# A change to a kernel

A Trainium2 kernel in raw Bass. Each change is traced through the code before it is run; then its result is given, and at the end why.

## The inputs

From the reference program:

~~~python
D_MODEL = 2048
BATCH = 1
SEQ = 256
DEPTH = 1
HG_HEADS = 8
HG_KDIM = 128
HG_VDIM = 128
HG_QF = HG_HEADS * HG_KDIM
HG_WIDTH = HG_HEADS * HG_VDIM
HG_CHUNK = 64
AT_HEADS = 16
AT_KV_HEADS = 2
AT_HEAD_DIM = 64
AT_GROUP = AT_HEADS // AT_KV_HEADS
AT_WIDTH = AT_HEADS * AT_HEAD_DIM
AT_KV_WIDTH = AT_KV_HEADS * AT_HEAD_DIM
WINDOW = 128
BLOCK = 128
D_FF = 4 * D_MODEL
EPS = 1e-6
SPLIT_SIZES = (HG_QF, HG_QF, HG_WIDTH, HG_WIDTH, AT_WIDTH, AT_KV_WIDTH, AT_KV_WIDTH, D_MODEL, D_MODEL)
D_IN = sum(SPLIT_SIZES)
N_DIFF_HEADS = 8
DIFF_QK_DIM = 64
DIFF_V_DIM = 2 * DIFF_QK_DIM
N_DSA_HEADS = 8
DSA_HEAD_DIM = 128
N_IDX_HEADS = 16
IDX_DIM = 64
INDEX_TOPK = 256
D_FF_2 = ((8 * D_MODEL // 3 + 255) // 256) * 256
ROPE_THETA = 500000.0
ROPE_FRACTION = 4
Q_BLOCK = 128
ADA_CHUNKS = 6
RMS_EPS = 1e-6
DIFF_Q = N_DIFF_HEADS * 2 * DIFF_QK_DIM
DIFF_K = N_DIFF_HEADS * 2 * DIFF_QK_DIM
DIFF_V = N_DIFF_HEADS * DIFF_V_DIM
DSA_Q = N_DSA_HEADS * DSA_HEAD_DIM
IDX_K = IDX_DIM
def setup_inputs(seed=0):
    out = dict(first_inputs(seed))
    for name, value in second_inputs(seed + 1).items():
        if name != "x":
            out[name + "_2"] = value
    return out
def setup_inputs(seed=0):
    import zlib
    import numpy as np
    out = dict(_drawn_inputs(seed))
    spreads = {}
    factors = {'q_norm': 3.48,
     'k_norm': 3.366,
     'sinks': 6.792,
     'g_attn_pre_2': 3.259,
     'g_attn_post_2': 4.676,
     'g_ffn_pre_2': 3.479,
     'g_ffn_post_2': 4.841,
     'lambda_q1_2': 64.0,
     'lambda_k1_2': 200.0,
     'lambda_q2_2': 4.103,
     'g_diff_sub_2': 5.543}
    for name, (base, spread) in spreads.items():
        noise = np.random.default_rng([zlib.crc32(name.encode()), seed]).standard_normal(out[name].shape)
        drawn = base * np.exp(spread * noise) if base else spread * noise
        out[name] = __import__('jax').numpy.asarray(drawn.astype(out[name].dtype))
    for name, factor in factors.items():
        out[name] = (out[name] * factor).astype(out[name].dtype)
    return out
~~~

## The kernel

This version passes the check below. Parts that the changes do not touch are left out, as marked.

~~~python
from contextlib import ExitStack
import numpy as np
import concourse.bass as bass
from concourse import mybir
F32 = mybir.dt.float32
F32R = mybir.dt.float32r
I32 = mybir.dt.int32
ACT = mybir.ActivationFunctionType
ALU = mybir.AluOpType
AX = mybir.AxisListType
P = 128
T = 256
# ... lines 13 to 18 left out
SC = 3 * P
QT = (slice(0, P), slice(P, SC))
KEYS = (P, T)
Z_HQ, Z_HF, Z_HI, Z_HG, Z_AQ, Z_AK, Z_AV, Z_AK_RAW, Z_MIX = 0, 8, 16, 24, 32, 40, 42, 43, 32
Z_DQ, Z_DK, Z_DV, Z_SQ, Z_SK, Z_SV, Z_IQ, Z_IKW, Z_IK, Z_FF2 = 0, 8, 16, 24, 32, 33, 34, 42, 43, 32
# ... lines 24 to 29 left out
    def __init__(self, before, steps, wide=None):
# ... lines 31 to 74 left out
def build(nc, x, norm_mix, w_in, lb_logits, hg_norm, q_norm, k_norm, sinks, w_hg_out, w_at_out,
# ... lines 76 to 84 left out
    with ctx:
# ... lines 86 to 176 left out
        tok = at("tok", [P, 2, 2, P], F32, 172)
# ... lines 178 to 196 left out
        ps = ctx.enter_context(nc.psum_tensor("ps", [P, 8, 512], F32))
        sems = {}
        def sem(name):
            if name not in sems:
                sems[name] = ctx.enter_context(nc.semaphore(name))
            return sems[name]
# ... lines 203 to 335 left out
        ropes = ([(Z_IQ + 2 * j, 2, 0) for j in range(4)] + [(Z_SK, 1, 1), (Z_IK, 1, 0)]
# ... lines 337 to 342 left out
        def half(m):
            return slice(64 * (m % 2), 64 * (m % 2) + 64)
# ... lines 345 to 361 left out
        def _(pe):
# ... lines 363 to 457 left out
            def pair_sums(ns, b, part=None):
                for n in part or ns:
                    _, kind, row, _ = pair_norms[n]
                    pe.wait_ge(sem("pair_squared"), n + 1)
                    for a in range(2):
                        c = 18 - 2 * (row + a)
                        mm = nc.tensor.matmul(ps[0:20, b, 0:T], sel[:, kind, c:c + 20], psq[:, n % 2, a, :],
                                              start=(n == ns[0] and a == 0), stop=(n == ns[-1] and a == 1))
                    mm.then_inc(sem("pair_summed"), 1)
            def pair_spreads(ns, banks, part=None):
                pe.wait_ge(sem("set_inverted"), PN_SETS.index(ns) + 1)
                for i, n in enumerate(ns):
                    if part is not None and n not in part:
                        continue
                    if i >= len(banks):
                        pe.wait_ge(sem("pair_normed"), n - len(banks) + 1)
                    for a in range(2):
                        c = P * (pair_norms[n][2] + a)
                        mm = nc.tensor.matmul(ps[:, banks[i % len(banks)], a * T:(a + 1) * T],
                                              spread[:, c:c + P], factors[:], start=True, stop=True)
                    mm.then_inc(sem("pair_spread"), 1)
            def first_turn(j):
                pe.wait_ge(sem("x_normed"), 2 * (j // 2) + 2)
                if j >= 4:
                    pe.wait_ge(sem("hs_lo"), 2 * (j - 4) + 2)
                for a in range(2):
                    for t in range(2):
                        mm = nc.tensor.transpose(ps[:, 4 + j % 4, a * T + t * P:a * T + (t + 1) * P],
                                                 xn[:, t, (2 * j + a) * P:(2 * j + a + 1) * P], ident[:])
                mm.then_inc(sem("xn_turned"), 1)
            def first_turn_after(j):
                return lambda: first_turn(j)
            def vectors_turn():
                pe.wait_ge(vectors_loaded, 16 * N_VECTORS)
                pe.wait_ge(sem("hs_lo"), 10)
                nc.tensor.transpose(ps[:, 4, 0:96], rows1[:], ident[0:96, 0:96])
                nc.tensor.transpose(ps[:, 4, P:P + NCOL], rows2[:], ident[0:NCOL, 0:NCOL]
                                    ).then_inc(sem("vectors_turned"), 1)
            pe.wait_ge(sem("ident_loaded"), 32)
            nc.tensor.transpose(ps[:, 3, 0:ND], rows2[0:ND, :], ident[0:ND, 0:ND]).then_inc(sem("vectors_turned"), 1)
            for j in range(4):
                first_turn(j)
            step(0, 0, 0, 0, FULL, from_hs, split=(sem("hs_lo"), 0),
                 after=dict([(h, first_turn_after(4 + h)) for h in range(4)] + [(5, vectors_turn)]))
            pe.wait_ge(sem("hs_lo"), ND)
            pe.wait_ge(sem("cols_ready"), 3)
            step(4, 0, 1, 0, FULL, from_hs)
            def normed_part(k, c0):
                return hs[:, k, c0:c0 + P]
            for s in range(2, 4):
                step(4 * s, 0, s, 0, FULL, from_hs)
            for d in range(2):
                pe.wait_ge(tile_summed, 20 + 4 * d)
                across(d, 16 + 4 * d, 4, 4 * d, normed_part)
            for s in range(6, 10):
                if s < 8:
                    pe.wait_ge(sem("v_ready"), 2 * s - 10)
                step(4 * s, 0, s - 2, 0, FULL, from_hs)
            def query_sums():
                pe.wait_ge(tile_summed, 4 * 9 + 4)
                pair_sums(PN_Q, 4)
            step(40, 0, 8, 0, FULL[:2], from_hs, after={3: query_sums})
            def hg_turn(h):
                e = h % 4
                pe.wait_ge(sem("hg_prepared"), 4 * h + 4)
                if h == 0:
                    pe.wait_ge(sem("pair_normed"), 4)
                else:
                    pe.wait_ge(sem("hg_tok"), h)
                    pe.wait_ge(sem("hg_att"), h)
                for i in range(2):
                    mm = nc.tensor.transpose(ps[:, 4, i * P:(i + 1) * P], ed[:, e, i * P:(i + 1) * P], ident[:])
                mm.then_inc(sem("hg_turned"), 1)
                for i in range(2):
                    mm = nc.tensor.matmul(ps[:, 5, i * P:(i + 1) * P], eb[:, e, i * P:(i + 1) * P],
                                          ea[:, e, i * P:(i + 1) * P], start=True, stop=True)
                mm.then_inc(sem("hg_scored"), 1)
            def hg_states(h):
                pe.wait_ge(sem("hg_tok"), h + 1)
                if h:
# ... lines 538 to 548 stand in the diff
            def hg_out(h):
                pe.wait_ge(sem("hg_att"), h + 1)
                pe.wait_ge(sem("hg_state"), 3 * (h + 1))
                if h:
                    pe.wait_ge(sem("hg_out"), h)
                o = ps[:, 7, 0:T]
                for i in range(2):
                    nc.tensor.matmul(o[:, i * P:(i + 1) * P], z[:, Z_HI + h, i * P:(i + 1) * P], att[:, h % 2, i * P:(i + 1) * P],
                                     start=True, stop=False)
                    for c in range(max(1, 2 * i), 2 * i + 2):
                        mm = nc.tensor.matmul(o[:, 64 * c:64 * c + 64], st[:, h % 2, c - 1, :],
                                              ec[:, h % 4, 64 * c:64 * c + 64], start=False, stop=c == 2 * i + 1)
                mm.then_inc(sem("hg_mixed"), 1)
# ... lines 562 to 567 stand in the diff
                mm.then_inc(sem("keys_doubled"), 1)
            def values_turn():
                pe.wait_ge(sem("hg_out"), 8)
                for kt in range(2):
                    mm = nc.tensor.transpose(ps[:, 7, kt * P:(kt + 1) * P], z[:, Z_AV, kt * P:(kt + 1) * P], ident[:])
                mm.then_inc(sem("v_turned"), 1)
            def swa_scores(u):
                g, heads = unit_heads(u)
                pe.wait_ge(sem("pair_normed"), 9)
                if u:
                    pe.wait_ge(SWA["masked"], 2 * u)
                for j, m in enumerate(heads):
                    for qt in range(2):
                        mm = nc.tensor.matmul(ps[:, 4 + j, QT[qt]],
                                              z[half(m), Z_AQ + 2 * g + m // 2, qt * P:(qt + 1) * P],
                                              z[half(m), Z_AK + g // 2, 0:KEYS[qt]], start=True, stop=True)
                    mm.then_inc(SWA["scored"], 1)
            def swa_turn(u):
                pe.wait_ge(SWA["weighted"], 4 * (u + 1))
                if u:
                    pe.wait_ge(sem("swa_out_lo"), u)
                for j in range(2):
                    for i in range(3):
                        mm = nc.tensor.transpose(ps[:, 6 + j, i * P:(i + 1) * P],
                                                 smw1[:, u % 4, j, i * P:(i + 1) * P], ident[:])
                    mm.then_inc(SWA["turned"], 1)
            def swa_mix(u):
                g, heads = unit_heads(u)
                pe.wait_ge(sem("v_ready"), 5)
                pe.wait_ge(SWA["pt_ready"], 2 * (u + 1))
                for j, m in enumerate(heads):
                    dst = ps[half(m), 6, 0:T]
                    v = vt1[:, :, 64 * (g // 2):64 * (g // 2) + 64]
                    w = pt1[:, 2 * (u % 2) + j, :]
                    nc.tensor.matmul(dst[:, 0:P], v[:, 0, :], w[:, 0:P], start=True, stop=True)
                    nc.tensor.matmul(dst[:, P:T], v[:, 0, :], w[:, P:2 * P], start=True, stop=False)
                    mm = nc.tensor.matmul(dst[:, P:T], v[:, 1, :], w[:, 2 * P:3 * P], start=False, stop=True)
                    mm.then_inc(SWA["mixed"], 1)
            def heads_of_first(n):
                if n == 0:
                    pe.wait_ge(sem("spread_loaded"), 2)
                    pair_spreads(PN_Q, (4, 5, 6, 7))
                h, later = (n - 2) // 2, n % 2
                if later and 1 <= h <= 8:
                    hg_out(h - 1)
                if 0 <= h < 8:
                    if later:
                        hg_states(h)
                    else:
                        hg_turn(h)
                if n == 20:
                    keys_double()
                if n in (21, 22, 23):
                    pair_sums(PN_HG, 5, part=PN_HG[2 * n - 42:2 * n - 40])
                if n == 24:
                    values_turn()
                if n == 25:
                    pe.wait_ge(sem("v_ready"), 5)
                    pair_spreads(PN_HG, (4, 5, 6, 7), part=PN_HG[:4])
                if n == 26:
                    pair_spreads(PN_HG, (4, 5, 6, 7), part=PN_HG[4:])
                if n % 2 == 0 and (n - 28) // 2 in UNITS:
                    swa_scores((n - 28) // 2)
                if n % 2 == 0 and (n - 34) // 2 in UNITS:
                    swa_turn((n - 34) // 2)
                if n % 2 == 1 and (n - 35) // 2 in UNITS:
                    swa_mix((n - 35) // 2)
            def heads_of_first_after(n):
                return lambda: heads_of_first(n)
            for s in range(8):
                if s < 2:
                    pe.wait_ge(tile_summed, 4 * LY.step + 4 + 4 * s)
                else:
                    pe.wait_ge(sem("gate_copied"), 2 * s - 2)
                across(2 + s, LG.panel + 4 * s, 4, (2, 0)[s % 2], normed_part,
                       after={h: heads_of_first_after(8 * s + h) for h in range(8)})
            pe.wait_ge(sem("swa_out_lo"), 8)
            def recurrent_part(k, c0):
                return ohg[:, k, c0:c0 + P]
            def window_part(k, c0):
                return oat[:, k, c0:c0 + P]
            def mixed_turn(q):
                pe.wait_ge(sem("mixture"), 2 * q + 2)
                for i in range(2):
                    for a in range(2):
                        for t in range(2):
                            mm = nc.tensor.transpose(ps[:, (4, 0)[q % 2] + i, a * T + t * P:a * T + (t + 1) * P],
                                                     mixed_rows[:, q % 2, t, (2 * i + a) * P:(2 * i + a + 1) * P],
                                                     ident[:])
                    mm.then_inc(sem("mixed_turned"), 1)
            def mixed_turn_after(q):
                return lambda: mixed_turn(q)
            for q in range(4):
                if q == 1:
                    pe.wait_ge(sem("gate_copied"), 16)
                if q >= 2:
                    pe.wait_ge(sem("hs_lo"), ND * FILL_MIXED + 4 * q - 4)
                p = LY.panel + 4 * q
                across(10 + 2 * q, p, 2, (4, 0)[q % 2], recurrent_part, after={2: mixed_turn_after(q - 1)} if q else {})
                across(11 + 2 * q, p + 2, 2, (6, 2)[q % 2], window_part)
            def mixed_part(k, c0):
                return hs[:, k, c0:c0 + P]
            def out_turn_after(q):
                return lambda: out_turn(q)
            for d in range(4):
                if d in (0, 2):
                    pe.wait_ge(sem("hs_lo"), ND * FILL_MIXED + (12, 16)[d // 2])
                across(18 + d, L4.panel + 4 * d, 4, (4, 6, 0, 2)[d], mixed_part,
                       split=(sem("hs_lo"), ND * FILL_MIXED) if d == 0 else None,
                       after={2: out_turn_after(d - 1) if d else mixed_turn_after(3)})
            def ffn_chunk(c):
                t = LF1.step + 4 * c
                for s in range(4):
                    if s < 2:
                        pe.wait_ge(across_summed, 8 * c + 4 + 4 * s)
                    if (c, s) == (0, 0):
                        pe.wait_ge(sem("hs_lo"), ND * FILL_FFN + 8)
                    if (c, s) == (0, 1):
                        pe.wait_ge(sem("rooted"), 1)
                    step(LF1.panel + 4 * s, 32 * c, t + s, 0, FULL, from_hs,
                         split=(sem("hs_lo"), ND * FILL_FFN) if (c, s) == (0, 0) else None,
                         after={1: out_turn_after(3), 4: factors_across} if (c, s) == (0, 0) else {})
                pe.wait_ge(tile_summed, 4 * (t + 4) + 4)
                for d in range(4):
                    if d == 2:
                        pe.wait_ge(tile_summed, 4 * (t + 4) + 8)
                    across(22 + 4 * c + d, LF1.panel + 32 * c + 16 + 4 * d, 4, (4, 6, 0, 2)[d], ff_part,
                           split=(sem("ff_lo"), 16 * c) if d == 0 else None, apart=4 if (c, d) == (3, 3) else 0)
            for c in range(4):
                ffn_chunk(c)
            rows_turns(0)
            def index_prepare():
                pe.wait_ge(tile_summed, 4 * L8B.step + 8)
                nc.tensor.matmul(ps[:, 7, 0:T], dup[0:64, 0, :], z[0:64, Z_IKW, :], start=True, stop=True
                                 ).then_inc(sem("keys_doubled"), 1)
                for kt in range(2):
                    nc.tensor.transpose(ps[:, 6, kt * P:(kt + 1) * P], z[:, Z_SV, kt * P:(kt + 1) * P], ident[:])
                    mm = nc.tensor.transpose(ps[:, 6, 2 * P + 16 * kt:2 * P + 16 * kt + 16],
                                             z[64:80, Z_IKW, kt * P:(kt + 1) * P], ident[64:80, 64:80])
                mm.then_inc(sem("v_turned"), 1)
            def index_scores(i):
                if i == 0:
                    pe.wait_ge(sem("rope_done"), 6)
# ... lines 711 to 722 stand in the diff
                    pe.wait_ge(sem("rope_done"), 10)
                else:
                    pe.wait_ge(DSA["masked"], 2 * u)
                for j in range(2):
                    for qt in range(2):
                        mm = nc.tensor.matmul(ps[:, 4 + j, QT[qt]], z[:, Z_SQ + 2 * u + j, qt * P:(qt + 1) * P],
                                              z[:, Z_SK, 0:KEYS[qt]], start=True, stop=True)
                    mm.then_inc(DSA["scored"], 1)
            def dsa_turn(u):
                pe.wait_ge(DSA["weighted"], 4 * (u + 1))
                if u:
                    pe.wait_ge(DSA["out_hi"], u)
                for j in range(2):
                    for i in range(3):
                        mm = nc.tensor.transpose(ps[:, 6 + j, i * P:(i + 1) * P],
                                                 smw1[:, u % 4, j, i * P:(i + 1) * P], ident[:])
                    mm.then_inc(DSA["turned"], 1)
            def mix(dst, v, w):
                nc.tensor.matmul(dst[:, 0:P], v[:, 0, :], w[:, 0:P], start=True, stop=True)
                nc.tensor.matmul(dst[:, P:T], v[:, 0, :], w[:, P:2 * P], start=True, stop=False)
                return nc.tensor.matmul(dst[:, P:T], v[:, 1, :], w[:, 2 * P:3 * P], start=False, stop=True)
            def dsa_mix(u):
                pe.wait_ge(DSA["pt_ready"], 2 * (u + 1))
                for j in range(2):
                    mix(ps[:, 6, j * T:(j + 1) * T], vts, pt1[:, 2 * (u % 2) + j, :]).then_inc(DSA["mixed"], 1)
            def diff_scores(u):
                pe.wait_ge(sem("rope_done"), 16 if u < 4 else 18)
                if u:
                    pe.wait_ge(DIFF["masked"], 2 * u)
                for j in range(2):
                    for qt in range(2):
                        mm = nc.tensor.matmul(ps[:, 4 + j, QT[qt]], z[half(j), Z_DQ + u, qt * P:(qt + 1) * P],
                                              z[half(j), Z_DK + u, 0:KEYS[qt]], start=True, stop=True)
                    mm.then_inc(DIFF["scored"], 1)
            def diff_turn(u):
                pe.wait_ge(DIFF["weighted"], 4 * (u + 1))
                if u:
                    pe.wait_ge(DIFF["pt_ready"], u)
                else:
                    pe.wait_ge(DSA["out_hi"], 4)
                for i in range(3):
                    mm = nc.tensor.transpose(ps[:, 6, i * P:(i + 1) * P], smw1[:, u % 4, 0, i * P:(i + 1) * P],
                                             ident[:])
                mm.then_inc(DIFF["turned"], 1)
            def diff_mix(u):
                pe.wait_ge(DIFF["pt_ready"], u + 1)
                pe.wait_ge(sem("v_ready"), 9 if u < 4 else 11)
                if u:
                    pe.wait_ge(DIFF["out_hi"], u)
                mix(ps[:, 7, 0:T], vtd[:, :, u, :], pt1[:, u % 2, :]).then_inc(DIFF["mixed"], 1)
# ... lines 773 to 779 stand in the diff
                if n - 6 in DSA_UNITS:
                    dsa_turn(DSA_UNITS[n - 6])
                if n - 7 in DSA_UNITS:
                    dsa_mix(DSA_UNITS[n - 7])
                if n in DIFF_UNITS:
                    diff_scores(DIFF_UNITS[n])
                if n - 6 in DIFF_UNITS:
                    diff_turn(DIFF_UNITS[n - 6])
                if n - 7 in DIFF_UNITS:
                    diff_mix(DIFF_UNITS[n - 7])
                if n == 94:
                    pe.wait_ge(DIFF["masked"], 16)
                    pair_sums(PN_DIFF, 4, part=PN_DIFF[0:2])
                if n == 97:
                    pair_sums(PN_DIFF, 4, part=PN_DIFF[2:3])
                if n == 98:
                    pair_sums(PN_DIFF, 4, part=PN_DIFF[3:4])
                if n == 100:
                    pe.wait_ge(sem("spread_loaded"), 3)
                    pair_spreads(PN_DIFF, (5, 6, 7, 4))
            pe.wait_ge(across_summed, 36)
            step(L7.panel, 0, L7.step, 0, FULL, from_hs, split=(sem("hs_lo"), ND * FILL_A),
                 after={h: turn_after(0, 3 + h) for h in range(5)})
            step(L7.panel + 4, 0, L7.step + 1, 0, FULL, from_hs)
            step(L7.panel + 8, 0, L7.step + 2, 0, FULL[:2] + [(2 * P, 80)], from_hs)
            def narrow_step(i):
                p = L7N.panel + 4 * i
                if i == 0:
                    pe.wait_ge(tile_summed, 4 * L8B.step + 4)
                for h in range(8):
                    slot = (2 * p + h) % WH_SLOTS
                    pe.wait_ge(wl_ready, 2 * p + h + 9)
                    for n, (c0, m) in enumerate(FULL):
                        if h == 0 and i:
                            pe.wait_ge(sem("proj_copied"), 4 * i - 3 + n)
                        for kk in range(2):
                            k = 2 * h + kk
                            w0 = 512 * kk + c0
                            sums = ps[:, n, 0:T]
                            nc.tensor.matmul(sums, wh[:, slot, w0:w0 + m], hs[:, k, 0:T], start=k == 0, stop=False)
                            nc.tensor.matmul(sums, wl[:, slot, w0:w0 + m], hs[:, k, 0:T], start=False, stop=False)
                            mm = nc.tensor.matmul(sums, wh[:, slot, w0:w0 + m], hs[:, k, T:2 * T], start=False,
                                                  stop=k == ND - 1)
                        if h == 7 and n < 3:
                            mm.then_inc(sem("proj_done"), 1)
                    mm.then_inc(half_used, 1)
                    heads_of_second(2 * (p - L7.panel) + h)
            for i in range(6):
                narrow_step(i)
            def values_part(k, c0):
                return hs[:, k, c0:c0 + P]
            def dsa_part(k, c0):
                return hs[:, k, c0:c0 + P]
            def diff_part(k, c0):
                return hs[:, 8 + k, c0:c0 + P]
            def heads_after(n):
                return lambda: heads_of_second(n)
            for d in range(2):
                pe.wait_ge(sem("proj_copied"), 22 + 2 * d)
                across(38 + d, L7V.panel + 4 * d, 4, 2 * d, values_part,
                       after={h: heads_after(72 + 8 * d + h) for h in range(8)})
            pe.wait_ge(sem("hs_lo"), ND * FILL_ATT + 8)
            for s in range(4):
                if s < 2:
                    pe.wait_ge(sem("v_ready"), 9 + 2 * s)
                else:
                    pe.wait_ge(across_copied, 2 * s - 2)
                across(40 + s, L8A.panel + 2 * s, 2, 2 * (s % 2), dsa_part,
                       after={h: heads_after(88 + 4 * s + h) for h in range(4)})
            for s in range(4):
                if s < 2:
                    pe.wait_ge(across_copied, 6 + 2 * s)
                else:
                    pe.wait_ge(sem("pair_normed"), 13)
                across(44 + s, L8B.panel + 2 * s, 2, 2 * s, diff_part,
                       split=(sem("hs_lo"), ND * FILL_ATT + 8) if s == 0 else None, apart=4 if s == 3 else 0)
            rows_turns(1)
            ff2_lo = sem("ff2_lo")
            for c in range(3):
                up = LF2.panel + 48 * c
# ... lines 860 to 879 left out
        def _(act):
# ... lines 881 to 1097 left out
            def hg_token(h):
                act.wait_ge(sem("hg_turned"), h + 1)
                if h >= 2:
                    act.wait_ge(sem("hg_mixed"), h - 1)
                nc.scalar.activation(tok[:, h % 2, :, :], ps[:, 4, 0:T].rearrange("p (a c) -> p a c", a=2),
# ... lines 1103 to 1105 left out
            def swa_exps(u):
                act.wait_ge(SWA["maxed"], u + 1)
                for j in range(2):
                    for qt in range(2):
                        p = smw1[:, u % 4, j, QT[qt]]
# ... lines 1111 to 1266 left out
            def index_relu(i):
                act.wait_ge(sem("idx_scored"), i + 1)
                if i >= 4:
                    act.wait_ge(sem("idx_added"), 2 * (i - 3))
                nc.scalar.activation(rl[:, i % 4, :], ps[:, 4 + i % 4, 0:SC], ACT.Relu).then_inc(sem("idx_relu"), 1)
            def exps(v, u):
                act.wait_ge(v["maxed"], u + 1)
                for j in range(2):
                    for qt in range(2):
                        p = smw1[:, u % 4, j, QT[qt]]
# ... lines 1277 to 1304 left out
            def heads_of_second(n):
                if n == 25:
                    keys_out(Z_IK, 1, 2, 7)
# ... lines 1308 to 1478 left out
        def _(dve):
# ... lines 1480 to 1701 left out
                    if s == 0 and h < 4:
                        first_low(4 + h)
                    if (s, h) == (1, 0):
                        setup_first()
                    if (s, h) == (1, 2):
                        setup_second()
                    if s == 1 and h in (1, 5):
                        angles(h // 4)
                to_z(0, s, s)
            def two_steps(lay, i, finish):
                for s in range(2):
                    p, t = lay.panel + 4 * s, lay.step + s
                    for h in range(8):
                        feed(2 * p + h + 4, 8 * i)
                    finish(i, s, t)
            two_steps(L1, 1, to_z)
            for n in range(32, 48):
                feed(n + 4, 0)
            def chunked(a):
                return a.rearrange("p h (c t) -> p (h c) t", t=64)
            def hg_shift(lo, n):
                b = slice(lo % 4, lo % 4 + n)
                cb = chunked(cum[:, lo:lo + n, :])
                for dst, at_ in ((ea, 31), (ed, 63)):
                    nc.vector.tensor_tensor(chunked(dst[:, b, :]), cb,
                                            cb[:, :, at_:at_ + 1].to_broadcast([P, 4 * n, 64]),
                                            ALU.subtract).then_inc(sem("hg_shifted"), 1)
            def hg_decay(lo, n, exps):
                b = slice(lo % 4, lo % 4 + n)
                dve.wait_ge(sem("hg_exp"), exps)
                nc.vector.tensor_copy(dl[:, b, :].rearrange("p h c -> p (h c)"), chunked(ec[:, b, :])[:, :, 63]
                                      ).then_inc(sem("hg_decay"), 1)
            def hg_products(h):
                for dst, src in ((ed, Z_HF), (eb, Z_HF), (ea, Z_HQ), (ec, Z_HQ)):
                    if dst is ec:
                        dve.wait_ge(sem("hg_decay"), max(1, h - 2))
                    nc.vector.tensor_tensor(dst[:, h % 4, :], dst[:, h % 4, :], z[:, src + h, :], ALU.mult
                                            ).then_inc(sem("hg_prepared"), 1)
            for s in range(6, 11):
                for h in range(8):
                    if (s, h) == (10, 5):
                        total(8, 0, 0, z[:, Z_AK_RAW, :])
                        total(8, 0, 1, z[:, Z_AV, :], inc=3)
                    feed(8 * s + h + 4, 0)
                    if (s, h) == (6, 3):
                        dve.wait_ge(sem("hg_func"), 1)
                        for j in range(8):
                            f = z[:, Z_HF + j, :]
                            nc.vector.tensor_scalar(f, f, omlb[:, j:j + 1], lbc[:, j:j + 1], ALU.mult, ALU.add
                                                    ).then_inc(sem("hg_forget"), 1)
                    if (s, h) == (7, 2):
                        dve.wait_ge(sem("hg_func"), 3)
                        k8 = z[:, Z_HF:Z_HF + 8, :]
                        nc.vector.tensor_scalar(k8, k8, -1.0, 1.0, ALU.mult, ALU.add).then_inc(sem("hg_key"), 1)
                        dve.wait_ge(sem("masks_loaded"), 48)
                    if s == 7 and h in (3, 4, 5, 6):
                        for j in (2 * h - 6, 2 * h - 5):
                            nc.vector.tensor_tensor_scan(cum[:, j, :], scan1[:], cum[:, j, :], 0.0, ALU.mult, ALU.add
                                                         ).then_inc(sem("hg_cum"), 1)
                    if (s, h) == (7, 7):
                        dve.wait_ge(sem("hg_cum"), 8)
                        hg_shift(0, 4)
                    if (s, h) == (8, 2):
                        nc.vector.memset(att[:], 0.0).then_inc(sem("att_cleared"), 1)
                        hg_decay(0, 4, 4)
                        dve.wait_ge(sem("hg_key"), 1)
                    if s == 8 and h in (3, 4, 5, 6):
                        hg_products(h - 3)
                    if (s, h) == (9, 0):
                        link(nc.vector.memset(factors[:].bitcast(F32), 0.0))
                    if (s, h) == (10, 4):
                        pair_invert(PN_Q)
                if s < 10:
                    for n in range(4):
                        total(s - 2, 0, n, z[:, 4 * s + n, :])
            def hg_mask(h):
                dve.wait_ge(sem("hg_scored"), h + 1)
                if h >= 2:
                    dve.wait_ge(sem("hg_mixed"), h - 1)
                nc.vector.copy_predicated(att[:, h % 2, :], hmask[:], ps[:, 5, 0:T]).then_inc(sem("hg_att"), 1)
# ... lines 1782 to 1788 stand in the diff
                        dve.wait_ge(sem("hg_state"), 3 * h + c)
                        ins = nc.vector.scalar_tensor_tensor(
                            out=st[:, h % 2, c, :], in0=st[:, h % 2, c - 1, :],
                            scalar=dl[:, h % 4, c:c + 1], in1=kv, op0=ALU.mult, op1=ALU.add)
                    ins.then_inc(sem("hg_state"), 1)
            def hg_store(h):
                dve.wait_ge(sem("hg_mixed"), h + 1)
                nc.vector.tensor_copy(z[:, Z_HI + h, :], ps[:, 7, 0:T]).then_inc(sem("hg_out"), 1)
            def swa_mask(u):
                g, heads = unit_heads(u)
                b = u % 4
                if u >= 4:
                    dve.wait_ge(SWA["turned"], 2 * (u - 3))
                for j, m in enumerate(heads):
                    dve.wait_ge(SWA["scored"], 2 * u + j + 1)
                    slope = float(np.float32(2.0) ** np.float32(-8.0 * (4 * g + m + 1) / 16))
                    nc.vector.scalar_tensor_tensor(out=smw1[:, b, j, :], in0=mask[:], scalar=-slope,
                                                   in1=ps[:, 4 + j, 0:SC], op0=ALU.mult, op1=ALU.add
                                                   ).then_inc(SWA["masked"], 1)
                dve.wait_ge(SWA["masked"], 2 * u + 2)
                m3, e3 = (a[:, b, :].rearrange("p (m a) -> p m a", a=2) for a in (mx4, es4))
                for qt in range(2):
                    nc.vector.tensor_reduce(m3[:, :, qt], smw1[:, b, :, QT[qt]], AX.X, ALU.max
                                            ).then_inc(SWA["peaked"], 1)
                dve.wait_ge(SWA["peaked"], 2 * u + 2)
                sk = sink_b[:, 2 * u:2 * u + 2].unsqueeze(2).to_broadcast([P, 2, 2])
                link(nc.vector.tensor_tensor(m3, m3, sk, ALU.max))
                link(nc.vector.tensor_tensor(e3, sk, m3, ALU.subtract))
                nc.vector.tensor_scalar(nmx4[:, b, :], mx4[:, b, :], -1.0, None, ALU.mult).then_inc(SWA["maxed"], 1)
            def swa_weigh(u):
                b = u % 4
                dve.wait_ge(SWA["expd"], 5 * (u + 1))
                link(nc.vector.tensor_tensor(su4[:, b, :], su4[:, b, :], es4[:, b, :], ALU.add))
                link(nc.vector.reciprocal(rs4[:, b, :], su4[:, b, :]))
                for j in range(2):
                    for qt in range(2):
                        p = smw1[:, b, j, QT[qt]]
                        i = 2 * j + qt
                        nc.vector.tensor_scalar(p, p, rs4[:, b, i:i + 1], None, ALU.mult
                                                ).then_inc(SWA["weighted"], 1)
            def swa_low(u):
                dve.wait_ge(SWA["out_hi"], u + 1)
                nc.vector.tensor_tensor(oat[:, u, T:2 * T], ps[:, 6, 0:T], oat[:, u, 0:T], ALU.subtract
                                        ).then_inc(sem("swa_out_lo"), 1)
            def hg_low(tiles):
                for h in tiles:
                    dve.wait_ge(sem("ohg_hi"), h + 1)
                    nc.vector.tensor_tensor(ohg[:, h, T:2 * T], z[:, Z_HI + h, :], ohg[:, h, 0:T], ALU.subtract
                                            ).then_inc(sem("ohg_lo"), 1)
            def heads_of_first(n):
                if n == 0:
                    pair_scale(PN_Q, (4, 5, 6, 7))
                h, later = (n - 2) // 2, n % 2
                if 0 <= h < 8:
                    if later:
                        hg_advance(h)
                    else:
                        if h == 0:
                            dve.wait_ge(sem("att_cleared"), 1)
                        hg_mask(h)
                if later and 1 <= h <= 8:
                    hg_store(h - 1)
                    if h <= 4:
                        hg_shift(h + 3, 1)
                if not later and 3 <= h <= 6:
                    hg_decay(h + 1, 1, 4 * h - 4)
                    hg_products(h + 1)
                if n == 23:
                    pair_invert(PN_HG)
                if n == 25:
                    pair_scale(PN_HG, (4, 5, 6, 7), part=PN_HG[:4])
                if n == 26:
                    pair_scale(PN_HG, (4, 5, 6, 7), part=PN_HG[4:])
                if n == 27:
                    for j in range(4):
                        o = z[:, Z_HI + 2 * j:Z_HI + 2 * j + 2, :]
                        dve.wait_ge(sem("pair_normed"), j + 6)
                        nc.vector.tensor_tensor(o, o, z[:, Z_HG + 2 * j:Z_HG + 2 * j + 2, :], ALU.mult
                                                ).then_inc(sem("hg_gated"), 1)
                if n == 29:
# ... lines 1869 to 1993 left out
            def index_add(i):
                dve.wait_ge(sem("idx_relu"), i + 1)
                for qt in range(2):
                    if i:
                        dve.wait_ge(sem("idx_added"), 2 * i + qt - 1)
                    nc.vector.scalar_tensor_tensor(out=sc[:, QT[qt]], in0=rl[:, i % 4, QT[qt]],
                                                   scalar=iw[:, qt, i:i + 1], in1=sc[:, QT[qt]],
                                                   op0=ALU.mult, op1=ALU.add).then_inc(sem("idx_added"), 1)
            picked = sem("picked")
            def pick(r):
# ... lines 2004 to 2006 left out
                for find in (True, False):
                    for qt in range(2):
                        if n >= 2:
                            dve.wait_ge(picked, n - 1)
                        if find:
                            ins = nc.vector.max(m8[:, qt, :], sc[:, QT[qt]])
                        else:
                            ins = nc.vector.match_replace(sc[:, QT[qt]], m8[:, qt, :], sc[:, QT[qt]], TAKEN)
# ... lines 2015 to 2021 left out
            def mask_and_max(v, u, scale, add):
# ... lines 2023 to 2029 left out
                for qt in range(2):
                    nc.vector.tensor_reduce(m3[:, :, qt], smw1[:, b, :, QT[qt]], AX.X, ALU.max
# ... lines 2032 to 2034 left out
            def dsa_weigh(u):
# ... lines 2036 to 2038 left out
                for j in range(2):
                    for qt in range(2):
                        p = smw1[:, b, j, QT[qt]]
# ... lines 2042 to 2049 left out
            def diff_weigh(u):
# ... lines 2051 to 2054 left out
                for qt in range(2):
                    p2 = smw1[:, b, 1, QT[qt]]
                    nc.vector.tensor_scalar(p2, p2, rs4[:, b, 2 + qt:3 + qt], None, ALU.mult
                                            ).then_inc(DIFF["weighted"], 1)
                for qt in range(2):
                    p1, p2 = smw1[:, b, 0, QT[qt]], smw1[:, b, 1, QT[qt]]
# ... lines 2061 to 2106 left out
            for s in range(3):
# ... lines 2108 to 2112 left out
                if s < 2:
                    for n in range(4):
                        total(L7.step + s, 0, n, z[:, Z_IQ + 4 * s + n, :])
# ... lines 2116 to 2228 left out
def constants():
# ... lines 2230 to 2244 left out
    dist = np.concatenate([(qt * P + p)[:, None] - np.arange(KEYS[qt])[None, :] for qt in range(2)], axis=1)
# ... lines 2246 to 2276 left out
~~~

## The check

Each version is built for the chip and then run in the instruction-level simulator with its race detector on. The run must end, and the outputs must be finite and agree with the reference within bounds. A version can fail by a data race, a semaphore race, a deadlock, NaN or inf, wrong values, a read of memory that it has not written, or a refusal by the build. The simulator fills memory that was never written with NaN and refuses most reads of bytes that still belong to an earlier tile.

## Change 1, to the kernel above

~~~diff
--- before.py
+++ after.py
@@ -538,11 +538,10 @@
                     pe.wait_ge(sem("hg_state"), 3 * h)
                 else:
                     pe.wait_ge(sem("v_ready"), 4)
-                for c in (0, 2, 1):
+                for c in (0, 1, 2):
                     r = half(c)
-                    if c == 1:
-                        pe.wait_ge(sem("hg_kv"), 2 * h + 1)
-                    mm = nc.tensor.matmul(ps[:, 6, c * P:(c + 1) * P], tok[r, h % 2, c // 2, :],
+                    mm = nc.tensor.matmul(ps[:, (6, 4)[c % 2], c * P + c % 2 * P:(c + 1) * P + c % 2 * P],
+                                          tok[r, h % 2, c // 2, :],
                                           z[r, Z_HI + h, c // 2 * P:c // 2 * P + P], start=True, stop=True)
                     if c:
                         mm.then_inc(sem("hg_kv"), 1)
@@ -562,6 +561,7 @@
             def keys_double():
                 pe.wait_ge(sem("masks_loaded"), 48)
                 pe.wait_ge(sem("hg_tok"), 8)
+                pe.wait_ge(sem("hg_state"), 24)
                 for h in range(2):
                     mm = nc.tensor.matmul(ps[:, 4, h * T:(h + 1) * T], dup[:, h, :], z[:, Z_AK_RAW, :],
                                           start=True, stop=True)
@@ -711,12 +711,13 @@
                     pe.wait_ge(sem("v_ready"), 7)
                     pe.wait_ge(sem("keys_ready"), 2)
                 if i >= 4:
-                    pe.wait_ge(sem("idx_relu"), i - 3)
-                for qt in range(2):
-                    mm = nc.tensor.matmul(ps[:, 4 + i % 4, QT[qt]],
-                                          z[half(i), Z_IQ + i // 2, qt * P:(qt + 1) * P],
-                                          z[half(i), Z_IK, 0:KEYS[qt]], start=True, stop=True)
-                mm.then_inc(sem("idx_scored"), 1)
+                    pe.wait_ge(sem("idx_relu"), i - 2)
+                for j in (i, i + 1):
+                    for qt in range(2):
+                        mm = nc.tensor.matmul(ps[:, 4 + j % 4, QT[qt]],
+                                              z[half(j), Z_IQ + j // 2, qt * P:(qt + 1) * P],
+                                              z[half(j), Z_IK, 0:KEYS[qt]], start=True, stop=True)
+                    mm.then_inc(sem("idx_scored"), 1)
             def dsa_scores(u):
                 if u == 0:
                     pe.wait_ge(sem("idx_relu"), 16)
@@ -773,7 +774,7 @@
             def heads_of_second(n):
                 if n == 25:
                     index_prepare()
-                if 33 <= n < 49:
+                if n in range(33, 49, 2):
                     index_scores(n - 33)
                 if n in DSA_UNITS:
                     dsa_scores(DSA_UNITS[n])
@@ -1782,7 +1783,7 @@
             def hg_advance(h):
                 dve.wait_ge(sem("hg_kv"), 2 * h + 2)
                 for c in range(3):
-                    kv = ps[:, 6, c * P:(c + 1) * P]
+                    kv = ps[:, (6, 4)[c % 2], c * P + c % 2 * P:(c + 1) * P + c % 2 * P]
                     if c == 0:
                         ins = nc.vector.tensor_copy(st[:, h % 2, 0, :], kv)
                     else:
~~~

### Trace

1. Hunks in order.
- H1, `hg_states` (PE): order `(0, 2, 1)` becomes `(0, 1, 2)`; the wait `hg_kv >= 2h+1` goes; output becomes `ps[:, (6, 4)[c % 2], c*P + c%2*P : ...]`. Touches banks 4 and 6 and `hg_kv`.
- H2, `keys_double` (PE): adds the wait `hg_state >= 24`.
- H3, `index_scores` (PE): scores j = i and i+1 per call; the wait becomes `idx_relu >= i-2`. Touches banks 4 to 7 and `idx_scored`.
- H4, `heads_of_second` (PE): calls at n = 33, 35, ..., 47.
- H5, `hg_advance` (DVE): `kv` takes the H1 expression.

2. H1 and H5 addresses. c=0: bank 6, columns 0:128, rows `half(0)` = 0:64. c=1: bank 4, columns 256:384, rows 64:128. c=2: bank 6, columns 256:384, rows 0:64. All lie inside 512 columns, and writer and reader use the same expression. The Trainium skill, "PSUM — Partial Sum Buffer", says different row tiles may not write one bank at the same time; the removed wait kept c=1 apart from c=2 in bank 6. Now bank 6 sees only rows 0:64 and c=1 is alone in its bank within this function.

3. `hg_kv` count. `if c:` still gives two increments per head, on c=1 and c=2. `hg_advance` waits for `2h+2`: 2 for h=0, 8 for h=3, 16 for h=7. The same PSUM page states that matmuls complete in program order, so c=2's increment covers c=0 and c=1. No other printed wait uses an odd value.

4. Schedule. With `h, later = (n-2)//2, n%2`, PE runs `hg_turn(h)` at n = 2h+2, and `hg_out(h-1)` then `hg_states(h)` at n = 2h+3. DVE runs `hg_mask(h)` at 2h+2, and `hg_advance(h)` then `hg_store(h-1)` at 2h+3. Users of bank 4 in this stretch: PE transposes into 0:256, ACT `hg_token` reads 0:256, and now PE c=1 writes and DVE reads 256:384. The PSUM page says two engines collide on a bank even at disjoint columns, so each pair needs an order.

5. PE c=1 write of head h against ACT's read in `hg_token(h)`. `hg_states` opens with `pe.wait_ge(sem("hg_tok"), h + 1)`. The increment of `hg_tok` is in left-out lines 1103 to 1105; the existing `hg_turn` wait on `hg_tok >= h` uses it for exactly this bank's reuse. ACT's next read needs `hg_turned >= h+2`, issued later on PE. Against the transposes of `hg_turn(h)`: complete, since `hg_tok` follows `hg_turned`.

6. First trip: did an earlier DVE read of bank 4, columns 256:512, finish? `pair_spreads(PN_Q, (4,5,6,7))` wrote it and `pair_scale` read it; `hg_turn(0)` waits `pair_normed >= 4` before any of this. For h >= 1, the write over the previous kv waits `hg_state >= 3h`, the end of `hg_advance(h-1)`.

7. Can `hg_turn(h+1)` write bank 4 while DVE still reads kv of head h there? Its waits are `hg_prepared >= 4h+8`, `hg_tok >= h+1`, `hg_att >= h+1`. `hg_att >= h+1` comes from `hg_mask(h)` at n = 2h+2, which precedes `hg_advance(h)` at n = 2h+3, so it orders nothing here. `hg_tok` is ACT's and precedes the c=1 write itself.

8. `hg_prepared` by hand. Heads 0 to 3 are prepared at `s == 8 and h in (3, 4, 5, 6)`, giving 16 before n=0. `hg_products(h+1)` for `3 <= h <= 6` runs at even n: head 4 at n=8, head 5 at n=10, head 6 at n=12, head 7 at n=14. `hg_turn(1)` at n=4 needs 8: met long before. `hg_turn(4)` at n=10 needs 20, from DVE n=8, while `hg_advance(3)` is at n=9. `hg_turn(7)` at n=16 needs 32, from n=14, while `hg_advance(6)` is at n=15. On every trip the wait is met ahead of the reading instruction.

9. Other PE waits between `hg_states(h)` and `hg_turn(h+1)`. The first printed wait on `hg_state >= 3(h+1)` is in `hg_out(h)` at n = 2h+5, one slot after `hg_turn(h+1)` at 2h+4. The body of `across` is left out. By analogy with `narrow_step`, each half waits on `wl_ready` for a slot several ahead of which DVE's `feed` runs; its lines are not printed and the order in the DVE loop is not printed either. The printed `feed(8*s+h+4, 0)` runs four halves ahead, so a wait there would name DVE work older than slot n=3. At step edges PE waits `tile_summed` or `gate_copied`. No printed line orders `hg_turn(1)`'s transposes into `ps[:, 4, 0:256]` after the `scalar_tensor_tensor` with `in1=ps[:, 4, 256:384]`.

10. The overlap window. After c=2 raises `hg_kv` to 2, DVE copies c=0, waits `hg_state >= 1`, then reads bank 4. PE meanwhile runs one half of `across` and then the transposes. All 128 partitions are used on both sides, so every quadrant is shared. ACT's `hg_token(1)` then reads bank 4 after `hg_turned >= 2`; its `hg_mixed` wait applies only from h=2 and, at `h-1`, covers `hg_out(h-2)`, so `hg_advance(h-2)` only. That is a second unordered pair, ACT read against DVE read. The bytes are disjoint, so values survive in a simulator that keeps bytes apart, but the bank conflict stands for h = 0 to 6.

11. H2. `keys_double` writes bank 4, columns 0:512, at n=20. `hg_state` reaches 3 x 8 = 24 at `hg_advance(7)`, n=17; `hg_out(7)` at n=19 already waits for 24. The wait is satisfiable, and it protects the last head only.

12. H3 and H4 bank reuse. i = 0, 2, ..., 14; 16 increments of `idx_scored` remain. i=0 writes banks 4 and 5, i=2 banks 6 and 7. i=4 writes j=4, 5 over j=0, 1 and waits `idx_relu >= 2`. i=8 waits 6, covering j=4, 5. i=14 waits 12, covering j=10, 11. Banks 6 and 7 from `index_prepare` are covered by `v_ready >= 7` and `keys_ready >= 2` at i=0.

13. Row tiles in H3: j even uses rows 0:64, j odd rows 64:128, in adjacent but different banks, which meets the rule of step 2. ACT reading bank 4+j%4 while PE writes j+1 touches different banks.

14. Deadlock in H3? PE at n = 33+i needs `index_relu(i-3)`. The earlier code needed `index_relu(i-4)` at that slot and `index_relu(i-3)` one slot later. The ACT call site is left out. `index_relu(i-3)` needs `idx_scored >= i-2`, given at n = 31+i, and `idx_added >= 2(i-6)`; nothing printed makes it depend on later PE work.

15. Weighing. Counts, addresses and the index hunks close on printed lines. The open fault is bank 4: DVE's read of the c=1 kv is unordered against the next head's transposes and ACT's token read, first at head 0 into head 1. It shares a bank rather than bytes, and an unprinted wait in `across` or a detector that flags only overlap in time could let it through. The forecast is a data race by PSUM bank conflict.

Verdict before the run: it fails with a data race (chance of passing: 30 in 100).

### Result

The version failed with a data race.

~~~text
PsumBankConflict: PSUM bank conflict (core 0): DVE READ(ps) and the earlier PE WRITE(ps) both use PSUM bank 4, partitions 0-31, and nothing orders them: the earlier instruction is PE instruction #1400 and engine DVE is only synchronized with PE instructions through #1386.
Prior Instruction I-2663 :  PE Matmult out=[dt.float32@ps_set+2176:[[4096, 128], [1, 128]]] in=[dt.float32@ident_79_set:[[128, 128], [1, 128]], dt.float32@ed_103_set+384:[[1024, 128], [1, 128]]] start_tensor_calc=True stop_tensor_calc=True is_transpose=True tile_size=(128, 128) tile_position=(0, 0)  update:S[hg_turned]++1
Current Instruction I-20503 : DVE TensorScalarPtr wait:S[hg_state]>=1 out=[dt.float32@st_109_set+128:[[768, 128], [1, 128]]] in=[dt.float32@st_109_set:[[768, 128], [1, 128]], dt.float32@dl_106_set+1:[[16, 128], [1, 1]], dt.float32@ps_set+2304:[[4096, 128], [1, 128]]] op0=AluOpType.mult reverse0=False op1=AluOpType.add reverse1=False apply_transpose=False is_tensor_scalar_addr=False is_scalar_tensor_tensor=True is_tensor_tensor_scan=False negate_second_output=False  update:S[hg_state]++1
~~~

## Trying a fix

Steps 9 and 10 found it: PE #1400 is `hg_turn(1)`'s second transpose (`ps` 2176, `ed` 384), I-20503 is `hg_advance(0)`'s c=1 read (`ps` 2304), both in bank 4. `hg_turn` must wait for the previous head's advance, `hg_state >= 3 * h`, which also orders ACT's token read through `hg_turned`.

~~~diff
--- before.py
+++ after.py
@@ -526,4 +526,5 @@
                     pe.wait_ge(sem("hg_tok"), h)
                     pe.wait_ge(sem("hg_att"), h)
+                    pe.wait_ge(sem("hg_state"), 3 * h)
                 for i in range(2):
                     mm = nc.tensor.transpose(ps[:, 4, i * P:(i + 1) * P], ed[:, e, i * P:(i + 1) * P], ident[:])
~~~

For heads 1 to 7, `hg_state >= 3 * h` means `hg_advance(h - 1)` has read bank 4 before the transposes begin; `keys_double` covers head 7. The advance needs `hg_kv >= 2 * h`, raised one slot earlier by `hg_states(h - 1)`, so no printed cycle arises. The next increment comes only after PE has passed the wait. The left-out `feed` order and a fault in the index hunks remain the risks. Chance of passing: 88 in 100.

The patched version passed the check.

The patched version passes the check and was not run on a chip. It cures the fault and keeps both bank 4 placement and index hunks. It gives up the overlap of `hg_turn(h)` with the end of `hg_advance(h - 1)`: `3 * h` counts the c=2 read too, though `3 * h - 1` already covers the bank 4 read. The feared `feed` order caused no deadlock there.

## Why change 1 failed

The deciding rule, in the Trainium skill, "PSUM — Partial Sum Buffer": two engines must be ordered per bank and quadrant, even at disjoint columns. That page reports an error status and wrong reads, so a run on a chip is open to both whenever the two accesses overlap (not run). Before the change `hg_advance` read only bank 6, which `hg_states` refills after `hg_state >= 3 * h`; the transposes in bank 4 needed no such wait.

The trace in hindsight. Steps 7 to 9 decided it: in the failing version no wait in `hg_turn(h+1)` follows `hg_advance(h)`.

Step 14 is false in "given at n = 31+i": `idx_scored >= i-2` needs j = i-3, scored by call i-4, at n = 29+i.

Step 5 rested on the left-out `hg_tok` increment, step 9 on a guess about `across` and `feed`, steps 12 and 14 on left-out producers and call sites. The first result settles step 15's doubts: `across` gave no order here, and the detector flags a missing order. The patched version keeps the index changes, and its pass clears them in the simulator only. Because of the left-out lines that steps 12 and 14 rest on, step 15 overstates in saying that the index hunks close on printed lines. Step 10's ACT pair was not reported, and the message shows head 0 only, not its range h = 0 to 6.

To carry over. When a matmul output and its reader move into free columns of a PSUM bank that other code uses, list every engine's access to that bank in the same quadrants, the next loop trip's writer included. For each access by another engine, find a wait that orders it before or after the new write or read, since disjoint columns do not separate the engines.
